# A change to a kernel

A Trainium2 kernel in raw Bass. Each change is traced through the code before it is run; then its result is given, and at the end why.

## The inputs

From the reference program:

~~~python
D_MODEL = 1024
BATCH = 1
SEQ = 1024
DEPTH = 1
POOL_WIDTH = D_MODEL // 2
POOL_GROUPS = 4
POOL_GROUP_DIM = POOL_WIDTH // POOL_GROUPS
POOL_WINDOWS = (2, 4, 8, 16)
N_HEADS = 8
HEAD_DIM = 64
ATTN_WIDTH = N_HEADS * HEAD_DIM
KV_DIM = HEAD_DIM
IDX_HEADS = 8
IDX_DIM = 64
TOPK_MAX = 256
ROPE_THETA = 500000.0
ROT_DIM = HEAD_DIM // 4
Q_BLOCK = 128
EPS = 1e-6
IN_SIZES = (
    POOL_WIDTH,
    POOL_WIDTH,
    ATTN_WIDTH,
    KV_DIM,
    KV_DIM,
    ATTN_WIDTH,
    IDX_HEADS * IDX_DIM,
    IDX_DIM,
    IDX_HEADS,
    D_MODEL,
    D_MODEL,
)
IN_WIDTH = 2 * POOL_WIDTH + 2 * ATTN_WIDTH + 2 * KV_DIM + IDX_HEADS * IDX_DIM + IDX_DIM + IDX_HEADS + 2 * D_MODEL
kernel_name = "hybrid_pool_dsa_gated_block"
_drawn_inputs = setup_inputs
def setup_inputs(seed: int = 0) -> dict:
    key = jax.random.key(seed)
    ks = jax.random.split(key, 16)
    f32 = jnp.float32
    x = jax.random.normal(ks[0], (BATCH, SEQ, D_MODEL), f32)
    c = jax.random.normal(ks[1], (BATCH, D_MODEL), f32)
    offsets = jax.random.randint(ks[2], (BATCH, 1), 0, 1024, dtype=jnp.int32)
    positions = offsets + jnp.arange(SEQ, dtype=jnp.int32)[None, :]
    w_ada = jax.random.normal(ks[3], (DEPTH, D_MODEL, 3 * D_MODEL), f32) * (0.5 * D_MODEL ** -0.5)
    b_ada = jax.random.normal(ks[4], (DEPTH, 3 * D_MODEL), f32) * 0.02
    norm_gain = 1.0 + 0.02 * jax.random.normal(ks[5], (DEPTH, D_MODEL), f32)
    w_in = jax.random.normal(ks[6], (DEPTH, D_MODEL, IN_WIDTH), f32) * D_MODEL ** -0.5
    w_pool_group = jax.random.normal(ks[7], (DEPTH, POOL_GROUPS, POOL_GROUP_DIM, POOL_GROUP_DIM), f32) * POOL_GROUP_DIM ** -0.5
    pool_scale = 1.0 + 0.02 * jax.random.normal(ks[8], (DEPTH, POOL_WIDTH), f32)
    q_norm_gain = 1.0 + 0.02 * jax.random.normal(ks[9], (DEPTH, HEAD_DIM), f32)
    k_norm_gain = 1.0 + 0.02 * jax.random.normal(ks[10], (DEPTH, HEAD_DIM), f32)
    w_branch_a = jax.random.normal(ks[11], (DEPTH, POOL_WIDTH, D_MODEL), f32) * POOL_WIDTH ** -0.5
    w_branch_b = jax.random.normal(ks[12], (DEPTH, ATTN_WIDTH, D_MODEL), f32) * ATTN_WIDTH ** -0.5
    w_out = jax.random.normal(ks[13], (DEPTH, D_MODEL, D_MODEL), f32) * D_MODEL ** -0.5
    return {"x": x, "c": c, "positions": positions, "w_ada": w_ada, "b_ada": b_ada,
            "norm_gain": norm_gain, "w_in": w_in, "w_pool_group": w_pool_group,
            "pool_scale": pool_scale, "q_norm_gain": q_norm_gain, "k_norm_gain": k_norm_gain,
            "w_branch_a": w_branch_a, "w_branch_b": w_branch_b, "w_out": w_out}
def setup_inputs(seed=0):
    import zlib
    import numpy as np
    out = dict(_drawn_inputs(seed))
    spreads = {}
    factors = {'b_ada': 6.435,
     'norm_gain': 8.0,
     'pool_scale': 8.0,
     'q_norm_gain': 8.0,
     'k_norm_gain': 8.0}
    for name, (base, spread) in spreads.items():
        noise = np.random.default_rng([zlib.crc32(name.encode()), seed]).standard_normal(out[name].shape)
        drawn = base * np.exp(spread * noise) if base else spread * noise
        out[name] = __import__('jax').numpy.asarray(drawn.astype(out[name].dtype))
    for name, factor in factors.items():
        out[name] = (out[name] * factor).astype(out[name].dtype)
    return out
~~~

## The kernel

This version passes the check below. Parts that the changes do not touch are left out, as marked.

~~~python
from contextlib import ExitStack
import numpy as np
import concourse.bass as bass
from concourse import mybir
F32, F32R, BF16, I32, U8 = (mybir.dt.float32, mybir.dt.float32r, mybir.dt.bfloat16, mybir.dt.int32, mybir.dt.uint8)
ACT, ALU, AX = mybir.ActivationFunctionType, mybir.AluOpType, mybir.AxisListType
P = 128
D = 1024
L = 1024
NT = L // P
KD = D // P
HALF = 512
H, HD = 8, 64
# ... lines 14 to 16 left out
TOPK = min(256, L // 4)
FREE_BLOCKS = TOPK // P
NSEL = NT - FREE_BLOCKS
EPS = 1e-6
GROUPS = 4
KA = 512 // P
CW = 256
# ... lines 24 to 31 left out
KR_KI, KR_WI, KR_K, KR_V, KR_W = 0, 64, 72, 136, 200
# ... lines 33 to 38 left out
def hybrid_layer(nc, x, c, positions, w_ada, b_ada, norm_gain, w_in, w_pool_group, pool_scale,
# ... lines 40 to 70 left out
    pieces_through = [sum(k // 4 for k, _ in chunks[:ci + 1]) for ci in range(len(chunks))]
    RAW = 2
    raw_ready, got = [], [0] * RAW
    for n, (ci, _) in enumerate(pieces):
# ... lines 75 to 78 left out
    MASK_UNIT = {8 + n: FREE_BLOCKS + n for n in range(NSEL)}
    assert max(MASK_UNIT) + 1 < 16 + WA_FIRST
    YB_STEP = dict(zip([48, 50, 52, 54, 56, 58, 61, 69], range(NT)))
    assert all(i >= max(H * b + 13, max(WA_STEP) + 1) for i, b in YB_STEP.items())
    assert len(YB_STEP) == NT and max(WA_STEP) < min(YB_STEP)
    pp_uses = []
    EARLY = [(0, 2), (0, 3), (1, 2), (1, 3)]
# ... lines 86 to 93 stand in the diff
    UNITS_B = [(i, m, f) for f in range(2) for i in range(2) for m in range(2)]
    UNITS_B += [(i, m, f) for i in range(2, 4) for f in range(2) for m in range(2)]
    WB_LAST = {max(n for n, unit in enumerate(UNITS_B) if unit[0] == i): i for i in range(4)}
    for kind, i in C_ORDER:
        pp_uses += [(kind, i, u) for u in range(4)]
# ... lines 99 to 119 left out
    pp_at = {use: n for n, use in enumerate(pp_uses)}
# ... lines 121 to 132 left out
    def chunk_done(ci):
        name = [k for k, v in name_of.items() if v == ci][0]
        kind, i = name if isinstance(name, tuple) else (name, 0)
        return max(pp_sig[n] for n, use in enumerate(pp_uses)
# ... lines 137 to 144 stand in the diff
    pt_uses += [(K_AFTER[h], "a") for h in K_AFTER]
    pt_uses += [(("qi", b, g), "a") for b in range(FREE_BLOCKS + 1, NT) for g in range(2)]
    pt_uses += [(("eqT", b), "a") for b in MASK_UNIT.values()]
# ... lines 148 to 159 left out
    pt_at, pt_done, na, nv = {}, [], 0, 0
    for n, (key, who) in enumerate(pt_uses):
        pt_at[key] = n
# ... lines 163 to 177 left out
    with ExitStack() as ctx:
        def alloc(stack, name, shape, dt=F32):
            return stack.enter_context(nc.sbuf_tensor(name, shape, dt))
        def sb(name, shape, dt=F32):
            return alloc(ctx, name, shape, dt)
        def sem(name):
            return ctx.enter_context(nc.semaphore(name))
# ... lines 185 to 196 left out
        shift = sb("shift", [P, 2 * KD])
        gmul = sb("gmul", [P, KD])
        rot_c = sb("rot_c", [P, NT, ROT])
        rot_s = sb("rot_s", [P, NT, ROT])
        ssx, rx, nx = sb("ssx", [P, NT]), sb("rx", [P, NT]), sb("nx", [P, NT])
        ssq, rq, nq = sb("ssq", [P, NT * H]), sb("rq", [P, NT * H]), sb("nq", [P, NT * H])
        ssk, rk, nk = sb("ssk", [P, NT]), sb("rk", [P, NT]), sb("nk", [P, NT])
# ... lines 204 to 221 left out
            sb(f"zone_{kib}".replace(".", "_"), [P, int(kib * 256)])
# ... lines 223 to 233 left out
        def tenants_start(s):
            return (alloc(s, "h_raw", [P, 4, HALF]), alloc(s, "wg_raw", [P, GROUPS, P]),
# ... lines 236 to 238 left out
                    alloc(s, "reduced", [P, 2, NT * NF]), alloc(s, "trig", [P, 2, NT * NF]))
        (h_raw, wg_raw, col_rows, pos_i, pos_f, gain_row, angle, turns, reduced, trig), score, y_row, gate_w = zone(
# ... lines 241 to 243 left out
            lambda s: alloc(s, "gate_w", [P, KD, HALF]))
        def tenants_first(s):
            return (alloc(s, "x_in", [P, NT, D]), alloc(s, "xT", [P, KD, HALF]), alloc(s, "ada_acc", [P, 2 * D]),
                    alloc(s, "kv_hi", [P, KD, KR_W], F32R), alloc(s, "kv_lo", [P, KD, KR_W], F32R))
        def tenants_a(s):
            kr = alloc(s, "kr", [P, NT, KR_W])
            kiT = alloc(s, "kiT", [P, 2, L], F32R)
            q = alloc(s, "q_all", [P, NT, H * HD])
            qiT = alloc(s, "qiT", [P, 2, H, P], F32R)
            qi = alloc(s, "qi", [P, NSEL, H * HD])
            qi_stk = alloc(s, "qi_stk", [P, H, 2 * HD], F32R)
# ... lines 255 to 264 stand in the diff
                ua, win = alloc(k, "ua", [P, 2, L]), alloc(k, "win", [P, 2, L])
            with ExitStack() as k:
                z_silu, mixed = alloc(k, "z_silu", [P, 2, L]), alloc(k, "mixed", [P, 2, HALF])
            with ExitStack() as k:
                bias, a_out = alloc(k, "bias", [P, bias_at(NT)], BF16), alloc(k, "a_out", [P, 2, HALF])
                eqT1 = alloc(k, "eqT1", [P, L], BF16)
            with ExitStack() as k:
# ... lines 272 to 281 left out
            with ExitStack() as k:
                junk = alloc(k, "junk", [P, 2, L], U8)
            with ExitStack() as k:
                eq, eqT0 = alloc(k, "eq", [P, 2, L], BF16), alloc(k, "eqT0", [P, L], BF16)
            with ExitStack() as k:
                gate, gate_acc = alloc(k, "gate", [P, D]), alloc(k, "gate_acc", [P, HALF])
            alloc(s, "zone_m", [P, 6 * 256])
# ... lines 289 to 295 stand in the diff
        logit, prob, pT, oT = att["logit"], att["prob"], att["pT"], att["oT"]
        pp = [ctx.enter_context(nc.psum_tensor(f"pp{i}", [P, 512], F32)) for i in range(2)]
        pt = [ctx.enter_context(nc.psum_tensor(f"pt{i}", [P, 512], F32)) for i in range(2)]
# ... lines 299 to 306 left out
        ada_in = [sem(f"ada_in{k}") for k in range(KD)]
# ... lines 308 to 310 left out
        dve_ready = sem("dve_ready")
        w_hi_done, w_lo_done = sem("w_hi_done"), sem("w_lo_done")
        pp_full, pp_free_a, pp_free_v = sem("pp_full"), sem("pp_free_a"), sem("pp_free_v")
        pt_full, pt_free_a, pt_free_v = sem("pt_full"), sem("pt_free_a"), sem("pt_free_v")
# ... lines 315 to 321 stand in the diff
        var_ready = sem("var_ready")
        q_scaled, q_roped = sem("q_scaled"), sem("q_roped")
# ... lines 324 to 348 left out
            if done[1]:
                eng.wait_ge(sem_v, done[1])
# ... lines 351 to 357 stand in the diff
            sp.dma_start(c_col[:], c.rearrange("a (p k) -> p (a k)", k=KD)).then_inc(c_in, 16)
            sp.dma_start(col_rows[0:8, :], norm_gain.rearrange("a (r p) -> (a r) p", p=P)).then_inc(cols_in, 16)
# ... lines 360 to 365 left out
            def load_piece(n):
                ci, p = pieces[n]
                if n >= RAW:
                    sp.wait_ge(w_lo_done, n - RAW + 1)
                for src, first, width, to in chunks[ci][1]:
                    view = src.rearrange("(k p) n -> p k n", p=P)
                    sp.dma_start(w_raw[:, n % RAW, :, to:to + width],
                                 view[:, 4 * p:4 * p + 4, first:first + width]).then_inc(raw_in[n % RAW], 16)
            def load_x(t):
                sp.dma_start(x_in[:, t, :], x[t * P:(t + 1) * P, :]).then_inc(x_tile_in[t], 16)
            load_piece(0)
            load_piece(1)
            for k in range(KD - 1):
                sp.dma_start(ada_w[:, k, :], ada[:, k, 0:2 * D]).then_inc(ada_in[k], 16)
# ... lines 380 to 391 stand in the diff
        def split_home(n):
            ci, p = pieces[n]
            width = sum(w for _, _, w, _ in chunks[ci][1])
            if ci == name_of["kv"]:
                return kv_hi[:, 4 * p:4 * p + 4, :], kv_lo[:, 4 * p:4 * p + 4, :], w_raw[:, n % RAW, :, 0:width]
            return (w_hi[:, slot(ci), 4 * p:4 * p + 4, 0:width], w_lo[:, slot(ci), 4 * p:4 * p + 4, 0:width],
                    w_raw[:, n % RAW, :, 0:width])
        def split_piece_hi(act, n):
            hi, _, raw = split_home(n)
            act.wait_ge(raw_in[n % RAW], raw_ready[n])
            nc.scalar.activation(hi, raw, ACT.Copy).then_inc(w_hi_done, 1)
        def split_piece_lo(pool, n):
            hi, lo, raw = split_home(n)
            pool.wait_ge(w_hi_done, n + 1)
            nc.gpsimd.tensor_tensor(lo, raw, hi.bitcast(F32), ALU.subtract).then_inc(w_lo_done, 1)
        def split_chunk_hi(act, ci):
            if ci >= len(chunks):
                return
            if ci >= 3:
                act.wait_ge(pp_full, chunk_done(ci - 2))
            for n, (cj, _) in enumerate(pieces):
                if cj == ci:
                    split_piece_hi(act, n)
        def split_chunk_lo(pool, ci):
            if ci >= len(chunks):
                return
            for n, (cj, _) in enumerate(pieces):
                if cj == ci:
                    split_piece_lo(pool, n)
        POOLED_ROUND = {("gb", 1, 0): 0, ("ua", 1, 1): 1, ("gb", 2, 1): 2, ("gb", 3, 1): 3}
        WB_AFTER = {HEADS + i: n for i, n in enumerate([1, 3, 0, 1, 3])}
# ... lines 423 to 431 stand in the diff
                n = pp_at[use]
                if pp_prev[n] is not None:
                    wait_done(pe, pp_done[pp_prev[n]], pp_free_a, pp_free_v)
                return pp[pp_bank[n]]
            def pt_claim(key):
                n = pt_at[key]
                if n >= 2:
                    wait_done(pe, pt_done[n - 2], pt_free_a, pt_free_v)
# ... lines 440 to 463 left out
            def yb_transposes(b):
# ... lines 465 to 468 left out
                last.then_inc(pt_full if b == NT - 1 else pp_full, 1)
            pe.wait_ge(consts, 1)
            pe.wait_ge(dve_ready, V_POS)
            o = pt_claim("cols")
            nc.tensor.transpose(o[:, 0:28], col_rows[:], ident[0:28, 0:28])
            nc.tensor.transpose(o[:, 32:32 + NT], pos_f[:], ident[0:NT, 0:NT]).then_inc(pt_full, 1)
            pe.wait_ge(rows_in, 32)
            o = pt_claim("gains")
            nc.tensor.matmul(o[:, 0:2 * HD], ones[0:1, :], gain_row[:], start=True, stop=True).then_inc(pt_full, 1)
# ... lines 478 to 487 stand in the diff
                last.then_inc(pt_full, 1)
            modulation = ps_claim("ada")
            def keep_warm(n):
                for _ in range(n):
                    nc.tensor.matmul(pp[1][:], ident_b[:], prefix[:, 0:512], start=True, stop=True)
            def ada_columns(k, first, end):
                for j in range(first, end):
                    nc.tensor.matmul(modulation[:, k * ADA_COLS + j:k * ADA_COLS + j + 1], ada_w[:, k, j * P:(j + 1) * P],
                                     c_silu[:, k:k + 1], start=True, stop=True)
# ... lines 497 to 510 stand in the diff
                pe.wait_ge(ada_sum, i + 1)
# ... lines 512 to 521 stand in the diff
                both = ps_claim(("kv2", f))
                o += [both[:, 0:HALF], both[:, HALF:2 * HALF]]
                for k in range(KD):
                    if f == 0 and k % 4 == 0:
                        pe.wait_ge(w_lo_done, k // 4 + 1)
                    if f == 1 and k + 2 < KD:
                        h_transposes(KD + k + 2)
                    pe.wait_ge(hT_hi_done, KD * f + k + 1)
                    if f == 0:
                        pe.wait_ge(hT_lo_v, k + 1)
                    elif k % 2 == 0:
                        pe.wait_ge(hT_lo_v, KD + k // 2 + 1)
                    else:
                        pe.wait_ge(hT_lo_p, (k + 1) // 2)
# ... lines 536 to 540 left out
            def rows_tile(kind, i, t, first=False):
                ci = name_of[(kind, i)]
                o = pp_claim((kind, i, t))
                for k in range(KD):
                    if first and k % 4 == 0:
                        pe.wait_ge(w_lo_done, pieces_through[ci - 1] + k // 4 + 1)
# ... lines 547 to 550 left out
                rows_tile("qi", i, t, first=t == 2)
# ... lines 552 to 555 left out
            def key_transposes(kind, s, f):
                pe.wait_ge(kst_ready, 1 if kind == "ki" else 2)
# ... lines 558 to 561 left out
                last.then_inc(pt_full, 1)
            def qi_transposes(b, groups=range(2)):
# ... lines 564 to 566 left out
                for g in groups:
# ... lines 568 to 571 left out
                    last.then_inc(pt_full, 1)
            def two_pass(o, q, kt_, n):
                for a in range(0, n, 512):
                    z = min(a + 512, n)
                    nc.tensor.matmul(o[:, a:z], q, kt_[:, 0, a:z], start=True, stop=False)
# ... lines 577 to 586 stand in the diff
                    last.then_inc(pp_full, 1)
            for i, t in LATE:
                rows_tile("qi", i, t)
                for key in QI_EXTRA.get((i, t), []):
                    if key[0] == "qi":
                        qi_transposes(FREE_BLOCKS, [key[2]])
                    else:
                        key_transposes(*key)
            step = Q_FIRST * KD
            for n in range(step):
                q_step(n)
            for b in range(FREE_BLOCKS, NT):
                pe.wait_ge(pt_free_a, pt_done[pt_at[("qi", b, 1)]][0])
                for h in range(H):
                    o = ps_claim(("idx", b, h))
                    two_pass(o, qiT[:, b % 2, h, :], kiT, keys(b)).then_inc(ps_full, 1)
                    if b == FREE_BLOCKS and h in K_AFTER:
# ... lines 604 to 610 stand in the diff
                for t in range(NT):
                    rows_tile("zb", i, t, first=t == 0)
            def channel_chunk(kind, i):
                ci = name_of[(kind, i)]
                pe.wait_ge(w_lo_done, pieces_through[ci])
# ... lines 616 to 620 left out
            for i in range(2):
                ci = name_of[("za", i)]
                pe.wait_ge(w_lo_done, pieces_through[ci])
# ... lines 624 to 634 left out
            def tie_transposes(b):
                pe.wait_ge(eq_ready, b - FREE_BLOCKS + 1)
# ... lines 637 to 639 left out
                last.then_inc(pt_full, 1)
            def tie_counts(b):
                pe.wait_ge(pt_free_a, pt_done[pt_at[("eqT", b)]][0])
                o = ps_claim(("cum", b))
                n = keys(b)
                for j in range(b + 1):
                    for a in range(0, n, 512):
                        z, lo = min(a + 512, n), max(a, j * P)
# ... lines 648 to 752 left out
            def gate_rows(g):
                pe.wait_ge(gate_sum, g + 1)
                o = pt_claim(("gate", g))
                nc.tensor.matmul(o[:], ones[:], gate_acc[:], start=True, stop=True).then_inc(pt_full, 1)
# ... lines 757 to 762 left out
            for i in range(4):
                ci = name_of[("wo", i)]
                pe.wait_ge(w_lo_done, pieces_through[ci])
# ... lines 766 to 778 left out
        def _(act):
            for t in range(NT // 2):
                act.dma_start(x_in[:, t, :], x[t * P:(t + 1) * P, :]).then_inc(x_tile_in[t], 16)
# ... lines 782 to 785 left out
            def pt_take(key):
                act.wait_ge(pt_full, pt_at[key] + 1)
                return pt[pt_at[key] % 2]
            def square(t):
                act.wait_ge(x_tile_in[t], 16)
                junk_x = (h_raw if t >= NT // 2 else xT)[:, 0:2, :].rearrange("p a q -> p (a q)")
                nc.scalar.activation(junk_x, x_in[:, t, :], ACT.Square, accum_out=ssx[:, t:t + 1]).then_inc(ssx_done, 1)
                act.drain()
            def sqrt_half(f):
                act.wait_ge(dve_ready, V_MEAN[f])
                nc.scalar.activation(rx[:, 4 * f:4 * f + 4], ssx[:, 4 * f:4 * f + 4], ACT.Sqrt).then_inc(sqrt_done, 1)
            def scale(t):
                nc.scalar.activation(x_in[:, t, :], x_in[:, t, :], ACT.Copy, scale=rx[:, t:t + 1]).then_inc(xn_done, 1)
            square(0)
            square(1)
            split_piece_hi(act, 0)
# ... lines 802 to 807 stand in the diff
                scale(t)
# ... lines 809 to 816 stand in the diff
                nc.scalar.activation(hT_hi[:, k, f * HALF:(f + 1) * HALF], h_raw[:, n % 4, :] if f else xT[:, k, :],
                                     ACT.Copy).then_inc(hT_hi_done, 1)
# ... lines 819 to 826 left out
            def pp_take(use):
                act.wait_ge(pp_full, pp_sig[pp_at[use]])
# ... lines 829 to 832 left out
            def yb_hi(b):
                o = pt_take(("yb", b)) if b == NT - 1 else pp_take(("yb", b))
                nc.scalar.activation(yT_hi[:, :, b * P:(b + 1) * P], o[:].rearrange("p (k q) -> p k q", q=P),
                                     ACT.Copy).then_inc(pt_free_a if b == NT - 1 else pp_free_a, 1)
            def kv_tiles(f):
                for t in range(4 * f, 4 * f + 2):
                    o = pp_take(("kv", 0, t))
                    nc.scalar.activation(kr[:, t, :], o[:, 0:KR_W], ACT.Copy).then_inc(pp_free_a, 1)
                act.wait_ge(ps_full, ps_value(("kv2", f)))
                o = ps[ps_at[("kv2", f)] % 2][:].rearrange("p (t w) -> p t w", t=2)
                nc.scalar.activation(kr[:, 4 * f + 2:4 * f + 4, :], o[:, :, 0:KR_W], ACT.Copy).then_inc(ps_free_a, 1)
            def qi_tile(i, t):
                o = pp_take(("qi", i, t))
                nc.scalar.activation(qi[:, t - FREE_BLOCKS, i * CW:(i + 1) * CW], o[:, 0:CW],
# ... lines 847 to 856 stand in the diff
            for n in range(KD + 1, 2 * KD):
                ht_hi(n)
# ... lines 859 to 861 left out
            def q_tile(i, t):
                o = pp_take(("q", i, t))
                nc.scalar.activation(q_all[:, t, i * CW:(i + 1) * CW], o[:, 0:CW], ACT.Copy).then_inc(pp_free_a, 1)
# ... lines 865 to 868 left out
            def qi_split_hi(b):
                n = b - FREE_BLOCKS
                act.wait_ge(qi_roped, n + 1)
                if n:
                    act.wait_ge(pt_full, pt_at[("qi", b - 1, 1)] + 1)
# ... lines 874 to 880 left out
            def zb_tile(i, t):
# ... lines 882 to 885 left out
                nc.scalar.activation(zb_out[:, s, :], o[:, 0:CW], ACT.Silu).then_inc(pp_free_a, 1)
                act.wait_ge(pp_free_a, pp_at[("zb", i, t)] + 1)
                act.dma_start(zb_dram[t * P:(t + 1) * P, i * CW:(i + 1) * CW], zb_out[:, s, :]).then_inc(zb_spilled[s], 16)
            for i, t in LATE:
                qi_tile(i, t)
                if (i, t) == (0, 6):
                    qi_split_hi(FREE_BLOCKS)
                for key in QI_EXTRA.get((i, t), []):
                    if key[0] == "qi":
                        qi_copies(FREE_BLOCKS, [key[2]])
                    else:
# ... lines 897 to 907 stand in the diff
                    if h == 0 and b + 1 < NT:
                        qi_split_hi(b + 1)
                    act.wait_ge(ps_full, ps_value(("idx", b, h)))
                    if n >= 2:
# ... lines 912 to 934 stand in the diff
            for s in range(4):
# ... lines 936 to 940 left out
            def gate_unit(kind, i, u):
# ... lines 942 to 944 left out
                nc.scalar.activation(stage[:, s, :], o[:], ACT.Sigmoid).then_inc(pp_free_a, 1)
                act.wait_ge(pp_free_a, pp_done[pp_at[(kind, i, u)]][0])
# ... lines 947 to 949 left out
            for kind, i in C_ORDER:
                for u, (m, f) in enumerate(UNITS):
                    if kind == "ua":
# ... lines 953 to 956 left out
                        nc.scalar.activation(ua[:, g % 2, f * HALF:(f + 1) * HALF], o[:], ACT.Copy).then_inc(pp_free_a, 1)
# ... lines 958 to 968 left out
            for i in range(2):
                for m in range(2):
# ... lines 971 to 976 left out
                    for f in range(2):
                        o = pp_take(("za", i, 2 * m + f))
                        nc.scalar.activation(z_silu[:, g % 2, f * HALF:(f + 1) * HALF], o[:], ACT.Silu).then_inc(pp_free_a, 1)
# ... lines 980 to 1126 left out
            def load_x(n):
# ... lines 1128 to 1130 left out
                act.dma_start(x_row[:, n % 4, :], x[t * P:(t + 1) * P, i * CW:(i + 1) * CW]).then_inc(x_row_in[n % 4], 16)
# ... lines 1132 to 1134 left out
            for n in range(4 * NT):
                i, t = n // NT, n % NT
                act.wait_ge(o_row_done, n + 1)
                act.dma_start(out[t * P:(t + 1) * P, i * CW:(i + 1) * CW], o_row[:, n % 4, :]).then_inc(stored[n % 4], 16)
# ... lines 1139 to 1149 left out
        def _(pool):
# ... lines 1151 to 1173 left out
            def ht_lo(n):
                k = n - KD
                pool.wait_ge(hT_hi_done, n + 1)
# ... lines 1177 to 1186 stand in the diff
            pool.wait_ge(wg_hi_done, 1)
            gp.tensor_tensor(wg_lo[:], wg_raw[:], wg_hi[:].bitcast(F32), ALU.subtract).then_inc(wg_lo_done, 1)
            def rope(v, t):
                cc = rot_c[:, t, :].unsqueeze(1).to_broadcast([P, H, ROT])
                ss = rot_s[:, t, :].unsqueeze(1).to_broadcast([P, H, ROT])
# ... lines 1192 to 1196 left out
            def qi_split_lo(b):
                n = b - FREE_BLOCKS
                pool.wait_ge(qi_hi, n + 1)
                nc.gpsimd.tensor_tensor(qi_stk[:, :, HD:2 * HD], qi[:, n, :].rearrange("p (h d) -> p h d", d=HD),
                                        qi_stk[:, :, 0:HD].bitcast(F32), ALU.subtract).then_inc(qi_lo, 1)
            def ya_rest(n):
# ... lines 1203 to 1205 left out
                nc.gpsimd.tensor_tensor(yT_lo[:, g, tok], z_silu[:, g % 2, tok], yT_hi[:, g, tok].bitcast(F32),
                                        ALU.subtract).then_inc(ya_lo, 1)
            pool.wait_ge(trig_done, 2)
            for n in range(NSEL):
                t = n + FREE_BLOCKS
                pool.wait_ge(pp_free_a, pp_at[("qi", 1, t)] + 1)
                rope(qi[:, n, :].rearrange("p (h d) -> p h d", d=HD), t).then_inc(qi_roped, 1)
# ... lines 1213 to 1217 left out
            def finish_query(t):
                pool.wait_ge(q_scaled, t + 1)
                rope(q_all[:, t, :].rearrange("p (h d) -> p h d", d=HD), t).then_inc(q_roped, 1)
                pool.wait_ge(q_roped, t + 1)
                pool.dma_start(q_dram[t * P:(t + 1) * P, :], q_all[:, t, :]).then_inc(q_spilled, 16)
            def causal_scores(b):
                pool.wait_ge(block_scored, b - FREE_BLOCKS + 1)
                own = slice(score_at(b) + b * P, score_at(b) + (b + 1) * P)
                gp.affine_select(out=score[:, own], in_=score[:, own], compare_op=ALU.is_ge, fill=MASKED, base=0,
                                 pattern=[[-1, P]], channel_multiplier=1).then_inc(masked, 1)
            for b in range(FREE_BLOCKS, NT):
                if b + 1 < NT:
# ... lines 1230 to 1243 stand in the diff
                pool.wait_ge(zb_spilled[s], 16 * 4)
            def window_mean(g):
                w = 2 << g
                pool.wait_ge(pp_free_a, pp_at[("ua", g // 2, 2 * (g % 2) + 1)] + 1)
# ... lines 1248 to 1260 left out
                gp.tensor_tensor(win[:, 0, :], other, ua[:, g % 2, :], ALU.subtract).then_inc(ua_used, 1)
            def pooled_low(g):
                pool.wait_ge(pooled_hi, g + 1)
                gp.tensor_tensor(yT_lo[:, g, :], win[:, 0, :], yT_hi[:, g, :].bitcast(F32), ALU.subtract).then_inc(pooled, 1)
# ... lines 1265 to 1278 left out
            for n in range(2 * GROUPS):
                g, f = n // 2, n % 2
                tok = slice(f * HALF, (f + 1) * HALF)
                pool.wait_ge(pp_free_a, pp_at[("mix", g // 2, 2 * (g % 2) + f)] + 1)
# ... lines 1283 to 1334 left out
        def _(dve):
# ... lines 1336 to 1345 left out
            v.tensor_copy(pos_col[:], pt[0][:, 32:32 + NT]).then_inc(pt_free_v, 1)
            dve.wait_ge(pt_full, pt_at["gains"] + 1)
            v.tensor_copy(gains[:], pt[1][:, 0:2 * HD]).then_inc(pt_free_v, 1)
            dve.drain()
            v.tensor_scalar(nx[:], pos_col[:], 0.0, None, ALU.add).then_inc(dve_ready, 1)
# ... lines 1351 to 1369 left out
            v.tensor_scalar(reduced[:], reduced[:], 3.1415925, -3.1415925, ALU.min, ALU.max).then_inc(dve_ready, 1)
            def rsqrt_step(y, mean, tmp):
                v.reciprocal(y, y)
                dve.drain()
                v.tensor_tensor(tmp, y, y, ALU.mult)
                dve.drain()
                v.tensor_tensor(tmp, tmp, mean, ALU.mult)
                dve.drain()
                v.tensor_scalar(tmp, tmp, -0.5, 1.5, ALU.mult, ALU.add)
                dve.drain()
                v.tensor_tensor(y, y, tmp, ALU.mult)
                dve.drain()
# ... lines 1382 to 1388 left out
            def mean_half(f):
                ts = slice(4 * f, 4 * f + 4)
                dve.wait_ge(ssx_done, NT if f else NT // 2)
                v.tensor_scalar(ssx[:, ts], ssx[:, ts], 1.0 / D, EPS, ALU.mult, ALU.add).then_inc(dve_ready, 1)
            def rsqrt_half(f):
                ts = slice(4 * f, 4 * f + 4)
# ... lines 1395 to 1400 stand in the diff
                dve.wait_ge(ada_in[k], 16)
                ada_product(k)
            v.tensor_scalar(col[:, 12 + KD:28], col[:, 12 + KD:28], 1.0, None, ALU.add)
            for i in range(4):
                dve.wait_ge(ada_end[i], 16)
                ada_product(KD - 1, slice(i * HALF, (i + 1) * HALF)).then_inc(ada_sum, 1)
# ... lines 1407 to 1414 left out
            def ht_lo(j):
                f, k = j // KD, j % KD
                tok = slice(f * HALF, (f + 1) * HALF)
                dve.wait_ge(hT_hi_done, j + 1)
                v.tensor_tensor(hT_lo[:, k, tok], h_raw[:, j % 4, :] if f else xT[:, k, :], hT_hi[:, k, tok].bitcast(F32),
                                ALU.subtract).then_inc(hT_lo_v, 1)
            for k in range(KD + 1):
                if k < KD:
                    if k == 0:
                        dve.wait_ge(pt_free_a, pt_done[pt_at[("h", KD - 1)]][0])
                    v.tensor_scalar(xT[:, k, :], xT[:, k, :], gmul[:, k:k + 1], shift[:, k:k + 1],
# ... lines 1426 to 1450 stand in the diff
            v.tensor_copy(rot_c[:, :, NF:ROT], cos)
# ... lines 1452 to 1454 left out
            v.tensor_copy(nq[:, 0:1], rx[:, 0:1]).then_inc(trig_done, 1)
            dve.wait_ge(wg_lo_done, 1)
            dve.wait_ge(pp_free_a, pp_at[("kv", 0, 5)] + 1)
            dve.wait_ge(ps_free_a, ps_done[ps_at[("kv2", 1)]][0])
            ki, kk, vv = kr[:, :, KR_KI:KR_KI + HD], kr[:, :, KR_K:KR_K + HD], kr[:, :, KR_V:KR_V + HD]
# ... lines 1460 to 1468 left out
            def stack_keys(u):
# ... lines 1470 to 1473 left out
                v.tensor_tensor(kst[:, 1, :, HD:2 * HD], u, kst[:, 0, :, HD:2 * HD].bitcast(F32),
                                ALU.subtract).then_inc(kst_ready, 1)
# ... lines 1476 to 1481 left out
            sq = score[:, 512:512 + NT * HD].rearrange("p (t d) -> p t d", d=HD)
# ... lines 1483 to 1486 left out
            v.tensor_scalar(ssk[:], ssk[:], 1.0 / HD, EPS, ALU.mult, ALU.add).then_inc(var_ready, 1)
            dve.wait_ge(sqrt_done, 3)
            rsqrt_step(rk[:], ssk[:], nk[:])
            v.tensor_tensor(kk, kk, rk[:].unsqueeze(2).to_broadcast([P, NT, HD]), ALU.mult)
            dve.drain()
            v.tensor_tensor(kk, kk, gains[:, HD:2 * HD].unsqueeze(1).to_broadcast([P, NT, HD]), ALU.mult)
            dve.drain()
# ... lines 1494 to 1502 stand in the diff
                s = score[:, score_at(b):score_at(b + 1)]
                for h in range(H):
                    n = (b - FREE_BLOCKS) * H + h
                    dve.wait_ge(ps_free_a, ps_done[ps_at[("idx", b, h)]][0])
                    w = w_idx[:, b, h:h + 1]
                    if h == 0:
                        ins = v.tensor_scalar(s, rel[:, n % 2, 0:keys(b)], w, None, ALU.mult)
                    else:
# ... lines 1511 to 1530 stand in the diff
                    b = n + FREE_BLOCKS
                    least = at_least if at_least is not None else cand[:, n:n + 1].bitcast(F32)
# ... lines 1533 to 1557 left out
            dve.sem_inc(bias_ready, 1)
            def mask_begin(b):
# ... lines 1560 to 1562 left out
                own = bias[:, bias_at(b):bias_at(b + 1)]
# ... lines 1564 to 1568 left out
            def mask_end(b):
# ... lines 1570 to 1572 left out
                ties, own = eq[:, b % 2, 0:keys(b)], bias[:, bias_at(b):bias_at(b + 1)]
# ... lines 1574 to 1706 left out
~~~

## The check

Each version is built for the chip and then run in the instruction-level simulator with its race detector on. The run must end, and the outputs must be finite and agree with the reference within bounds. A version can fail by a data race, a semaphore race, a deadlock, NaN or inf, wrong values, a read of memory that it has not written, or a refusal by the build. The simulator fills memory that was never written with NaN and refuses most reads of bytes that still belong to an earlier tile.

## Change 1, to the kernel above

~~~diff
--- before.py
+++ after.py
@@ -86,8 +86,9 @@
     LATE = [(0, 4), (0, 5), (0, 6), (0, 7), (1, 4), (1, 5), (1, 6), (1, 7)]
     pp_uses += [("kv", 0, 0), ("kv", 0, 1)] + [("qi", i, t) for i, t in EARLY]
     pp_uses += [("kv", 0, 4), ("kv", 0, 5)] + [("qi", i, t) for i, t in LATE]
-    for i in range(2):
-        pp_uses += [("q", i, t) for t in range(NT)]
+    Q_ORDER = [(0, 0), (0, 1), (1, 0), (1, 1)] + [(i, t) for t in range(2, NT) for i in range(2)]
+    Q_FIRST = 4
+    pp_uses += [("q", i, t) for i, t in Q_ORDER]
     for i in range(2):
         pp_uses += [("zb", i, t) for t in range(NT)]
     UNITS = [(m, f) for m in range(2) for f in range(2)]
@@ -137,8 +138,8 @@
                    if use[:2] == (kind, i) or (kind == "za" and use[:2] == ("mix", i)))
     pt_uses = [("cols", "v"), ("gains", "v")]
     pt_uses += [(("h", n), "a" if n < KD else "v") for n in range(2 * KD)]
-    QI_EXTRA = {(1, 4): [("ki", 0, 0)], (1, 5): [("ki", 0, 1)], (1, 6): [("ki", 1, 0), ("qi", FREE_BLOCKS, 0)],
-                (1, 7): [("ki", 1, 1), ("qi", FREE_BLOCKS, 1)]}
+    QI_EXTRA = {(0, 6): [("ki", 0, 0)], (0, 7): [("ki", 0, 1)], (1, 4): [("ki", 1, 0)],
+                (1, 5): [("ki", 1, 1), ("qi", FREE_BLOCKS, 0)], (1, 6): [("qi", FREE_BLOCKS, 1)]}
     K_AFTER = {1: ("k", 0, 0), 2: ("k", 0, 1), 3: ("k", 1, 0), 4: ("k", 1, 1)}
     for use in LATE:
         pt_uses += [(key, "a") for key in QI_EXTRA.get(use, [])]
@@ -255,10 +256,10 @@
             with ExitStack() as k:
                 kst = alloc(k, "kst", [P, 2, NT, P], F32R)
             with ExitStack() as k:
-                zb_out = alloc(k, "zb_out", [P, 4, CW])
+                zb_out, q_sq = alloc(k, "zb_out", [P, 4, CW]), alloc(k, "q_sq", [P, 2, H * HD])
             alloc(s, "zone_k", [P, 8 * 256])
             rel = alloc(s, "rel", [P, 2, L])
-            return q, qi, kiT, qi_stk, qiT, kr, kst, rel, zb_out
+            return q, qi, kiT, qi_stk, qiT, kr, kst, rel, zb_out, q_sq
         def tenants_c(s):
             yT_hi, yT_lo = alloc(s, "yT_hi", [P, KA, L], F32R), alloc(s, "yT_lo", [P, KA, L], F32R)
             with ExitStack() as k:
@@ -289,7 +290,7 @@
             return (yT_hi, yT_lo, ua, win, z_silu, mixed, bias, a_out, e_in, stage, eq, (eqT0, eqT1), m_raw, junk,
                     gate, gate_acc, x_row, o_row)
         (x_in, xT, ada_acc, kv_hi, kv_lo), ta, tc = zone(70.5, tenants_first, tenants_a, tenants_c)
-        q_all, qi, kiT, qi_stk, qiT, kr, kst, rel, zb_out = ta
+        q_all, qi, kiT, qi_stk, qiT, kr, kst, rel, zb_out, q_sq = ta
         (yT_hi, yT_lo, ua, win, z_silu, mixed, bias, a_out, e_in, stage, eq, eqT, m_raw, junk,
          gate, gate_acc, x_row, o_row) = tc
         q_row, z_row, q_stk, qT = att["q_row"], att["z_row"], att["q_stk"], att["qT"]
@@ -315,7 +316,7 @@
         ps_full, ps_free_a, ps_free_v = sem("ps_full"), sem("ps_free_a"), sem("ps_free_v")
         ada_sum = sem("ada_sum")
         c_silu_done, ssx_done, sqrt_done, trig_done = sem("c_silu_done"), sem("ssx_done"), sem("sqrt_done"), sem("trig_done")
-        xn_done, xn_done_v, h_raw_done = sem("xn_done"), sem("xn_done_v"), sem("h_raw_done")
+        xn_done, h_raw_done = sem("xn_done"), sem("h_raw_done")
         hT_hi_done, hT_lo_v, hT_lo_p = sem("hT_hi_done"), sem("hT_lo_v"), sem("hT_lo_p")
         wg_hi_done, wg_lo_done = sem("wg_hi_done"), sem("wg_lo_done")
         qi_roped, kst_ready = sem("qi_roped"), sem("kst_ready")
@@ -351,7 +352,7 @@
         V_POS, V_COL, V_SIN = 1, 2, 3
         V_MEAN, V_RSQRT = {0: 4, 1: 6}, {0: 5, 1: 7}
         ADA_COLS = 2 * D // P
-        ADA_PE = 2
+        ADA_PE = 1
         PARTS = ADA_PE + 1
         @block.sync
         def _(sp):
@@ -380,12 +381,12 @@
             for i in range(4):
                 ch = slice(i * HALF, (i + 1) * HALF)
                 sp.dma_start(ada_w[:, KD - 1, ch], ada[:, KD - 1, ch]).then_inc(ada_end[i], 16)
+            load_piece(2)
             load_x(4)
             load_x(5)
-            load_piece(2)
+            load_piece(3)
             load_x(6)
             load_x(7)
-            load_piece(3)
             sp.dma_start(wg_raw[:], w_group.rearrange("g c d -> c g d")).then_inc(group_in, 16)
             for n in range(4, len(pieces)):
                 load_piece(n)
@@ -423,9 +424,13 @@
         assert sum(WB_AFTER.values()) == 2 * KA
         GATE_LOADS = 5
         GATE_UNIT = NT + 5
-        Q_FIRST = 2
-        q_after = {(b, h): 2 if b < NT - 2 else 3 for b in range(FREE_BLOCKS, NT) for h in range(H)}
-        assert sum(q_after.values()) == (2 * NT - Q_FIRST) * KD
+        Q_STEPS = 2
+        assert Q_STEPS * NSEL * H == (2 * NT - Q_FIRST) * KD
+        SPLIT_BY_V = 4
+        NORM_AT = {(FREE_BLOCKS, 1): 0, (FREE_BLOCKS, 4): 1}
+        NORM_AT.update({(b, 2): b - 1 for b in range(FREE_BLOCKS + 1, NT)})
+        ROOT_AT = {(b, h + 1): t for (b, h), t in NORM_AT.items()}
+        SCALE_AT = {(b, h + 2): t for (b, h), t in NORM_AT.items()}
         @block.tensor
         def _(pe):
             def pp_claim(use):
@@ -478,10 +483,7 @@
             def h_transposes(n):
                 f, k = n // KD, n % KD
                 if k == 0:
-                    if f == 0:
-                        pe.wait_ge(xn_done, NT // 2)
-                    else:
-                        pe.wait_ge(xn_done_v, NT // 2)
+                    pe.wait_ge(xn_done, NT // 2 * (f + 1))
                 o = pt_claim(("h", n))
                 for j in range(4):
                     last = nc.tensor.transpose(o[:, j * P:(j + 1) * P], x_in[:, 4 * f + j, k * P:(k + 1) * P], ident[:])
@@ -497,14 +499,7 @@
             pe.wait_ge(c_silu_done, 1)
             pe.wait_ge(ada_in[0], 16)
             ada_columns(0, 0, ADA_COLS)
-            h_transposes(0)
-            h_transposes(1)
-            pe.wait_ge(ada_in[1], 16)
-            ada_columns(1, 0, ADA_COLS // 2)
-            h_transposes(2)
-            h_transposes(3)
-            ada_columns(1, ADA_COLS // 2, ADA_COLS)
-            for n in range(4, KD):
+            for n in range(KD):
                 h_transposes(n)
             keep_warm(12)
             for i in range(4):
@@ -512,10 +507,8 @@
                 for j in range(4 * i, 4 * i + 4):
                     last = nc.tensor.matmul(modulation[:, ADA_PE * ADA_COLS + j:ADA_PE * ADA_COLS + j + 1],
                                             ada_acc[:, j * P:(j + 1) * P], ones[:, 0:1], start=True, stop=True)
-                if i < 3:
-                    keep_warm(2)
             last.then_inc(ps_full, 1)
-            keep_warm(7)
+            keep_warm(4)
             def kv_half(f):
                 ci = name_of["kv"]
                 o = [pp_claim(("kv", 0, 4 * f)), pp_claim(("kv", 0, 4 * f + 1))]
@@ -577,10 +570,10 @@
                     last = nc.tensor.matmul(o[:, a:z], q, kt_[:, 1, a:z], start=False, stop=True)
                 return last
             def q_step(n):
-                i, t, k = n // (NT * KD), n // KD % NT, n % KD
+                (i, t), k = Q_ORDER[n // KD], n % KD
                 ci = name_of[("q", i)]
-                if t == 0 and k == 0:
-                    pe.wait_ge(w_lo_done, pieces_through[ci])
+                if t == 0 and k % 4 == 0:
+                    pe.wait_ge(w_lo_done, pieces_through[ci - 1] + k // 4 + 1)
                 o = pp_claim(("q", i, t)) if k == 0 else pp[pp_bank[pp_at[("q", i, t)]]]
                 last = rows_step(o, t, ci, k, CW)
                 if k == KD - 1:
@@ -604,7 +597,7 @@
                         key_transposes(*K_AFTER[h])
                     if h == 5 and b + 1 < NT:
                         qi_transposes(b + 1)
-                    for _ in range(q_after[(b, h)]):
+                    for _ in range(Q_STEPS):
                         q_step(step)
                         step += 1
             for i in range(2):
@@ -802,6 +795,8 @@
             square(2)
             split_piece_hi(act, 1)
             square(3)
+            act.wait_ge(dve_ready, V_SIN)
+            nc.scalar.activation(trig[:], reduced[:], ACT.Sin).then_inc(trig_done, 1)
             sqrt_half(0)
             act.wait_ge(dve_ready, V_RSQRT[0])
             for t in range(NT // 2):
@@ -809,8 +804,6 @@
             for n in range(KD):
                 o = pt_take(("h", n))
                 nc.scalar.activation(xT[:, n, :], o[:], ACT.Copy).then_inc(pt_free_a, 1)
-            act.wait_ge(dve_ready, V_SIN)
-            nc.scalar.activation(trig[:], reduced[:], ACT.Sin).then_inc(trig_done, 1)
             def ht_hi(n):
                 f, k = n // KD, n % KD
                 act.wait_ge(h_raw_done, n + 1)
@@ -847,10 +840,15 @@
                                      ACT.Copy).then_inc(pp_free_a, 1)
             kv_tiles(0)
             sqrt_half(1)
+            split_piece_hi(act, 4)
             qi_tile(0, 2)
-            split_piece_hi(act, 4)
+            act.wait_ge(dve_ready, V_RSQRT[1])
+            scale(4)
+            scale(5)
+            split_piece_hi(act, 5)
             qi_tile(0, 3)
-            split_piece_hi(act, 5)
+            scale(6)
+            scale(7)
             qi_tile(1, 2)
             ht_hi(KD)
             qi_tile(1, 3)
@@ -897,11 +895,16 @@
                         key_copy(*key)
                 if t == NT - 1:
                     split_chunk_hi(act, name_of[("qi", i)] + 2)
-            act.wait_ge(var_ready, 1)
-            nc.scalar.activation(rk[:], ssk[:], ACT.Sqrt).then_inc(sqrt_done, 1)
+                if (i, t) == (1, 4):
+                    act.wait_ge(var_ready, 1)
+                    nc.scalar.activation(rk[:], ssk[:], ACT.Sqrt).then_inc(sqrt_done, 1)
+            def query_root(t):
+                own = slice(t * H, (t + 1) * H)
+                act.wait_ge(var_ready, t + 2)
+                nc.scalar.activation(rq[:, own], ssq[:, own], ACT.Sqrt).then_inc(sqrt_done, 1)
             step = Q_FIRST * KD
-            for t in range(Q_FIRST):
-                q_tile(0, t)
+            for i, t in Q_ORDER[:Q_FIRST]:
+                q_tile(i, t)
             for b in range(FREE_BLOCKS, NT):
                 for h in range(H):
                     n = (b - FREE_BLOCKS) * H + h
@@ -912,23 +915,22 @@
                         act.wait_ge(rel_used, n - 1)
                     nc.scalar.activation(rel[:, n % 2, 0:keys(b)], ps[ps_at[("idx", b, h)] % 2][:, 0:keys(b)],
                                          ACT.Relu).then_inc(ps_free_a, 1)
+                    if (b, h) in ROOT_AT:
+                        query_root(ROOT_AT[b, h])
                     if b == FREE_BLOCKS and h in K_AFTER:
                         key_copy(*K_AFTER[h])
                     if h == 5 and b + 1 < NT:
                         qi_copies(b + 1)
-                    for _ in range(q_after[(b, h)]):
-                        step += 1
-                        if step % KD == 0:
-                            q_tile((step // KD - 1) // NT, (step // KD - 1) % NT)
-                            if step == NT * KD:
-                                split_chunk_hi(act, name_of[("q", 0)] + 2)
-            split_chunk_hi(act, name_of[("q", 1)] + 2)
+                    step += Q_STEPS
+                    if step % KD == 0:
+                        i, t = Q_ORDER[step // KD - 1]
+                        q_tile(i, t)
+                        if t == NT - 1:
+                            split_chunk_hi(act, name_of[("q", i)] + 2)
+            query_root(NT - 1)
             for i in range(2):
                 for t in range(NT):
                     zb_tile(i, t)
-                    if (i, t) == (0, 4):
-                        act.wait_ge(var_ready, 2)
-                        nc.scalar.activation(rq[:], ssq[:], ACT.Sqrt).then_inc(sqrt_done, 1)
                 split_chunk_hi(act, name_of[("zb", i)] + 2)
             act.wait_ge(q_spilled, 16 * NT)
             act.wait_ge(rel_used, NSEL * H)
@@ -1177,10 +1179,8 @@
                 tok = slice(HALF, 2 * HALF)
                 gp.tensor_tensor(hT_lo[:, k, tok], h_raw[:, n % 4, :], hT_hi[:, k, tok].bitcast(F32),
                                  ALU.subtract).then_inc(hT_lo_p, 1)
-            split_piece_lo(pool, 0)
-            split_piece_lo(pool, 1)
-            pool.wait_ge(hT_lo_v, 5)
-            for n in range(2, 6):
+            pool.wait_ge(dve_ready, V_RSQRT[1])
+            for n in range(SPLIT_BY_V, 6):
                 split_piece_lo(pool, n)
             for n in range(KD + 1, 2 * KD, 2):
                 ht_lo(n)
@@ -1230,14 +1230,14 @@
                     qi_split_lo(b + 1)
                 if b > FREE_BLOCKS:
                     causal_scores(b - 1)
-                if b == 5:
-                    split_chunk_lo(pool, name_of[("zb", 0)])
+                for t, at in SCALE_AT.items():
+                    if t[0] == b:
+                        finish_query(at)
+            split_chunk_lo(pool, name_of[("zb", 0)])
             causal_scores(NT - 1)
             split_chunk_lo(pool, name_of[("zb", 1)])
-            for t in range(NT):
-                finish_query(t)
-                if t == 4:
-                    split_chunk_lo(pool, name_of[("ua", 0)])
+            finish_query(NT - 1)
+            split_chunk_lo(pool, name_of[("ua", 0)])
             split_chunk_lo(pool, name_of[("gb", 0)])
             pool.wait_ge(q_spilled, 16 * NT)
             for s in range(4):
@@ -1395,6 +1395,12 @@
                 dve.wait_ge(sqrt_done, 2 if f else 1)
                 rsqrt_step(rx[:, ts], ssx[:, ts], nx[:, ts])
                 v.tensor_copy(nx[:, ts], rx[:, ts]).then_inc(dve_ready, 1)
+            def split_piece_v(n):
+                hi, lo, raw = split_home(n)
+                dve.wait_ge(w_hi_done, n + 1)
+                v.tensor_tensor(lo, raw, hi.bitcast(F32), ALU.subtract).then_inc(w_lo_done, 1)
+            split_piece_v(0)
+            split_piece_v(1)
             mean_half(0)
             rsqrt_half(0)
             for k in range(ADA_PE, KD - 1):
@@ -1426,25 +1432,25 @@
                                     ALU.mult, ALU.add).then_inc(h_raw_done, 1)
                 if k:
                     ht_lo(k - 1)
+                if k == KD - 1:
+                    split_piece_v(2)
+            split_piece_v(3)
             mean_half(1)
             rsqrt_half(1)
-            for t in range(NT // 2, NT):
-                v.tensor_scalar(x_in[:, t, :], x_in[:, t, :], rx[:, t:t + 1], None, ALU.mult).then_inc(xn_done_v, 1)
-            for n in range(KD, 2 * KD + 2):
-                if n < 2 * KD:
-                    k = n % KD
-                    dve.wait_ge(pt_full, pt_at[("h", n)] + 1)
-                    if n >= KD + 4:
-                        if n % 2 == 0:
-                            dve.wait_ge(hT_lo_v, KD + (n - KD - 4) // 2 + 1)
-                        else:
-                            dve.wait_ge(hT_lo_p, (n - KD - 5) // 2 + 1)
-                    v.tensor_scalar(h_raw[:, n % 4, :], pt[pt_at[("h", n)] % 2][:], gmul[:, k:k + 1], shift[:, k:k + 1],
-                                    ALU.mult, ALU.add).then_inc(h_raw_done, 1)
-                    dve.wait_ge(h_raw_done, n + 1)
-                    dve.sem_inc(pt_free_v, 1)
-                if n >= KD + 2 and n % 2 == 0:
-                    ht_lo(n - 2)
+            for n in range(KD, 2 * KD):
+                k = n % KD
+                dve.wait_ge(pt_full, pt_at[("h", n)] + 1)
+                if n >= KD + 4:
+                    if n % 2 == 0:
+                        dve.wait_ge(hT_lo_v, KD + (n - KD - 4) // 2 + 1)
+                    else:
+                        dve.wait_ge(hT_lo_p, (n - KD - 5) // 2 + 1)
+                v.tensor_scalar(h_raw[:, n % 4, :], pt[pt_at[("h", n)] % 2][:], gmul[:, k:k + 1], shift[:, k:k + 1],
+                                ALU.mult, ALU.add).then_inc(h_raw_done, 1)
+                dve.wait_ge(h_raw_done, n + 1)
+                dve.sem_inc(pt_free_v, 1)
+                if n % 2 == 0:
+                    ht_lo(n)
             dve.wait_ge(trig_done, 1)
             sin, cos = (trig[:, s, :].rearrange("p (t f) -> p t f", f=NF) for s in range(2))
             v.tensor_copy(rot_c[:, :, 0:NF], cos)
@@ -1494,9 +1500,23 @@
             rope_keys(kk)
             dve.wait_ge(pt_full, pt_at[("ki", 1, 1)] + 1)
             stack_keys(kk)
+            def norm_query(t):
+                dve.wait_ge(pp_free_a, pp_at[("q", 1, t)] + 1)
+                if t == 0:
+                    dve.wait_ge(pt_full, pt_at[("k", 1, 1)] + 1)
+                own = q_sq[:, t % 2, :]
+                v.tensor_tensor(own, q_all[:, t, :], q_all[:, t, :], ALU.mult)
+                dve.drain()
+                part = ssq[:, t * H:(t + 1) * H]
+                v.tensor_reduce(part, own.rearrange("p (h d) -> p h d", d=HD), AX.X, ALU.add)
+                dve.drain()
+                v.tensor_scalar(part, part, 1.0 / HD, EPS, ALU.mult, ALU.add).then_inc(var_ready, 1)
             def scale_query(t):
+                part = slice(t * H, (t + 1) * H)
+                dve.wait_ge(sqrt_done, t + 4)
+                rsqrt_step(rq[:, part], ssq[:, part], nq[:, part])
                 qv = q_all[:, t, :].rearrange("p (h d) -> p h d", d=HD)
-                v.tensor_tensor(qv, qv, rq[:, t * H:(t + 1) * H].unsqueeze(2).to_broadcast([P, H, HD]), ALU.mult)
+                v.tensor_tensor(qv, qv, rq[:, part].unsqueeze(2).to_broadcast([P, H, HD]), ALU.mult)
                 dve.drain()
                 v.tensor_tensor(qv, qv, gains[:, 0:HD].unsqueeze(1).to_broadcast([P, H, HD]), ALU.mult).then_inc(q_scaled, 1)
             for b in range(FREE_BLOCKS, NT):
@@ -1511,20 +1531,14 @@
                         dve.wait_ge(rel_used, n)
                         ins = v.scalar_tensor_tensor(s, rel[:, n % 2, 0:keys(b)], w, s, ALU.mult, ALU.add)
                     ins.then_inc(rel_used, 1)
+                    if (b, h) in NORM_AT:
+                        norm_query(NORM_AT[b, h])
+                    if (b, h) in SCALE_AT:
+                        scale_query(SCALE_AT[b, h])
                 dve.wait_ge(rel_used, (b - FREE_BLOCKS + 1) * H)
                 dve.sem_inc(block_scored, 1)
-            for t in range(NT):
-                dve.wait_ge(pp_free_a, pp_at[("q", 1, t)] + 1)
-                sq = rel[:, t % 2, 0:H * HD]
-                v.tensor_tensor(sq, q_all[:, t, :], q_all[:, t, :], ALU.mult)
-                dve.drain()
-                v.tensor_reduce(ssq[:, t * H:(t + 1) * H], sq.rearrange("p (h d) -> p h d", d=HD), AX.X, ALU.add)
-            dve.drain()
-            v.tensor_scalar(ssq[:], ssq[:], 1.0 / HD, EPS, ALU.mult, ALU.add).then_inc(var_ready, 1)
-            dve.wait_ge(sqrt_done, 4)
-            rsqrt_step(rq[:], ssq[:], nq[:])
-            for t in range(NT):
-                scale_query(t)
+            norm_query(NT - 1)
+            scale_query(NT - 1)
             dve.wait_ge(masked, NSEL)
             def count(at_least):
                 for n in range(NSEL):
~~~

### Trace

1. Hunks in order.
 - `Q_ORDER`, `Q_FIRST = 4`: order of the q uses of `pp`.
 - `QI_EXTRA`: key and qi transposes move earlier; `pt_uses` order follows.
 - `q_sq` [P,2,512] F32 joins `zb_out` in one sub-stack of `tenants_a`.
 - `xn_done_v` is removed; `ADA_PE` goes from 2 to 1.
 - sync: `load_piece(2)` and `load_piece(3)` come before x tiles 4 and 6.
 - `Q_STEPS = 2`, `SPLIT_BY_V`, `NORM_AT`, `ROOT_AT`, `SCALE_AT`.
 - PE: `h_transposes` waits, ada columns, `q_step`, keep_warm counts.
 - ACT: Sin moved, `scale(4..7)`, split order, the rk root moved, `query_root`, zone loop.
 - Pool: splits 0 to 3 go to DVE; `finish_query` moves into the score loop.
 - DVE: `split_piece_v`, no scaling of x, new `ht_lo` order, `norm_query`, `scale_query`.

2. Q counts. `Q_ORDER` holds 4 + 6·2 = 16 entries. NSEL = 8 − 2 = 6, so 2·6·8 = 96 and (16−4)·8 = 96; the assert holds. PE does 32 steps first, then 2 per (b,h). ACT reaches step%8==0 every 4 heads: at (2,3) entry 4 = (0,2), at (2,7) entry 5 = (1,2), at (3,3) (0,3), at (3,7) (1,3). So (1,t) is copied at (t,7), and (1,7) at (7,7).

3. norm times. `NORM_AT`: (2,1):0, (2,4):1, (3,2):2, (4,2):3, ..., (7,2):6, then 7 after the loop. Tile b−1 at (b,2) needs (1,b−1), copied by ACT at (b−1,7), earlier. For tiles 0 and 1, ACT copies all four before the loop. No cycle here.

4. Roots. ACT at (b,h+1) waits `var_ready >= t+2`. The key norm is the first increment, norm_query(0) the second; t+2 matches. DVE issues norm at (b,h), which needs idx (b,h) copied. ACT reaches h+1 after its relu, whose `rel_used` wait is n−1, already issued by DVE before. For t=0, DVE norm also waits `pt_full` for ("k",1,1), which PE issues after idx (2,4) through `K_AFTER[4]`. ACT at (2,2) calls `query_root(0)` after its relu for h=2 and before the copies of `K_AFTER[2]`.

5. Does that close a cycle? `K_AFTER` = {1: k00, 2: k01, 3: k10, 4: k11}. DVE at (2,1) runs `norm_query(0)`, waiting for `pt_full` at k11. PE must issue idx (2,2), (2,3), (2,4), then k11. ACT at (2,2) waits in `query_root(0)` for `var_ready >= 2`, which comes only from that `norm_query(0)`. PE for idx (2,4) needs a ps bank: `ps` has two (`% 2`), so idx (2,4) needs the relu of (2,2) done, which precedes the root: satisfied. PE k11 is issued after idx (2,4). Its pt slot: `pt_claim` needs the use two earlier released. Order in `pt_uses`: k00, k01, k10, k11 consecutively. k11 needs k01 copied (`pt_free_a`), done by `key_copy(*K_AFTER[2])` in ACT at (2,2), after `query_root(0)`.

6. The order in ACT's body is relu, then `if (b, h) in ROOT_AT: query_root(ROOT_AT[b, h])`, then `if b == FREE_BLOCKS and h in K_AFTER: key_copy(*K_AFTER[h])`. `ROOT_AT` maps (b,h+1), so (2,1) gives (2,2):0. ACT at h=2 sits at `var_ready >= 2` before copying k01. So PE's claim of k11 waits for n−2.

7. Test of n−2: is k11 two after k01? `pt_uses += [(K_AFTER[h], "a") for h in K_AFTER]` gives dict order 1,2,3,4, so indices p, p+1, p+2, p+3. `pt_claim` prints `if n >= 2: wait_done(pe, pt_done[n - 2], pt_free_a, pt_free_v)`. k11 at p+3 waits for p+1 = k01, whose reader is "a". `wait_done` counts `pt_free_a` up to and including k01's copy. The claim inside `key_transposes` is unprinted, but the bank is written there and `pt_claim` is the only printed path.

8. Also idx (2,4) precedes k11 on PE: it needs the relu of (2,2), fine. PE's `K_AFTER[3]` k10 claim needs k00 copied at (2,1), done. q steps: PE after (2,3) has done entry 4; the pp bank may need earlier q copies, all before the loop. So PE does reach the k11 claim and stops.

9. Could `var_ready` reach 2 otherwise? Increments shown: `v.tensor_scalar(ssk[:], ...).then_inc(var_ready, 1)` once, and norm_query's last op once per t. `norm_query(0)` is behind `if t == 0: dve.wait_ge(pt_full, pt_at[("k", 1, 1)] + 1)`. `pt_full` counts in use order, so k11's own transposes are required: PE signals one increment per use through `last.then_inc(pt_full, 1)`. Value pt_at+1 needs use p+3 itself. No other pt use follows earlier; qi(3) transposes come at h=5.

10. Is `key_transposes` for k blocked or shortened by the key wait? It waits `kst_ready` 2, from `stack_keys(kk)` before the DVE score loop: met. That does not alter step 5. Why the wait exists: `q_sq` shares the zone with `kst` (both at the same sub-stack base), and k11's transposes are the last read of `kst`. So the wait guards real memory, yet its place at (2,1) is too early.

11. Remaining places. DVE `split_piece_v(0..3)` and Pool 4, 5: `w_lo_done` is incremented by two engines; Pool waits `V_RSQRT[1]` = dve_ready 7, which follows `split_piece_v(3)` on DVE, whose completion is covered by later DVE work that waits on `sqrt_done`. ACT's `split_piece_hi(4)` follows `sqrt_half(1)`, and raw pieces load after `w_lo_done`, satisfied by DVE. `scale(4..7)` write `xn_done` 5..8 and PE awaits 8 for the second half. PE starts second-half transposes inside kv half 1, as before.

12. `ht_lo` for n even immediately follows its own `h_raw` write; it waits `hT_hi_done` n+1 from ACT, which waits `h_raw_done` n+1, already given. ACT's n=KD copy comes after `qi_tile(1,2)`, which PE issues before kv half 1 is needed. The rk root at (1,4) needs `var_ready` 1 from the key norm; ki copies at (0,6) to (1,5) partly follow it. DVE waits `pt_full` of ki11 before `stack_keys(kk)`, after the ssk norm, so the norm does not depend on it.

13. Weighing. The cycle of steps 5 to 9 is independent of timing: DVE at (2,1) waits for PE's k11; PE waits for ACT's copy of k01; ACT waits at (2,2) for DVE's `var_ready` 2. It precedes every later stage and lies in program order, so the forecast is that the three engines stop in the first selected block. The one dependence on an omitted line is that `key_transposes` claims through `pt_claim`.

Verdict before the run: it deadlocks (chance of passing: 4 in 100).

### Result

The version deadlocked.

~~~text
DeadlockException: Deadlock detected!
simulate(): machine quiescent with 35 timeline(s) still parked — deadlock:
  core 0 I-100: parked on SemWait { wait: SyncWait { sync_type: semaphore, id: 129, ant_name: Some("w_lo_done"), wait_mode: sem_ge_imm, wait_value: Some(11), wait_reg: None }, receive_overhead_ns: 0 }
  core 0 I-1063: parked on SemWait { wait: SyncWait { sync_type: semaphore, id: 134, ant_name: Some("pt_free_a"), wait_mode: sem_ge_imm, wait_value: Some(16), wait_reg: None }, receive_overhead_ns: 29 }
  core 0 I-6352: parked on SemWait { wait: SyncWait { sync_type: semaphore, id: 153, ant_name: Some("var_ready"), wait_mode: sem_ge_imm, wait_value: Some(2), wait_reg: None }, receive_overhead_ns: 8 }
~~~

## Trying a fix

Steps 5 to 9 found it: I-6352 is ACT's `var_ready` 2 in `query_root(0)`; I-1063, at `pt_free_a` 16, is likely PE's k11 claim; I-100 is `load_piece(12)`, downstream. The message is cut before DVE's entry. Tile 0 must move to (2,4), tile 1 to (2,5).

~~~diff
--- before.py
+++ after.py
@@ -428,5 +428,5 @@
         assert Q_STEPS * NSEL * H == (2 * NT - Q_FIRST) * KD
         SPLIT_BY_V = 4
-        NORM_AT = {(FREE_BLOCKS, 1): 0, (FREE_BLOCKS, 4): 1}
+        NORM_AT = {(FREE_BLOCKS, 4): 0, (FREE_BLOCKS, 5): 1}
         NORM_AT.update({(b, 2): b - 1 for b in range(FREE_BLOCKS + 1, NT)})
         ROOT_AT = {(b, h + 1): t for (b, h), t in NORM_AT.items()}
~~~

ACT now copies k01 at (2,2) and k11 at (2,4), both before `query_root(0)` at (2,5), so DVE's k11 wait at (2,4) can end. Roots fall at heads 5 and 6, scales at 6 and 7; tile order, counts and `q_sq` halves stay right. Root 1 may precede scale 0's wait, but ACT orders both increments. A later fault hidden by the deadlock is the main risk. Chance of passing: 77 in 100.

The patched version passed the check.

The run confirms that a later norm for tile 0 ends the ring, and this check found no second fault; the patched version was not run on a chip. By `pt_uses`, a `pt_free_a` of 16 counts eight `"h"`, four `"ki"` and the two block-2 `"qi"` uses, then k00 and k01, so I-1063 is PE's k11 claim, waiting for the copy of k01. The patch cures the fault and keeps the wait for k11. It gives up three heads of earliness for tile 0 and one for tile 1. On ACT, `key_copy(*K_AFTER[h])` before `query_root(ROOT_AT[b, h])` would also break the ring, with `NORM_AT` unchanged; that was not tried. So "must move to (2,4)" was too strong. Tile 0 at (2,2) would also do, by the printed order: its root would fall at (2,3), after ACT copies k01, and tile 1 could stay at (2,4). That was not tried either.

## Why change 1 failed

The rule comes from the code: a semaphore wait never ends when every increment that could satisfy it can come only after that wait, in its own engine's order or through waits on other engines. The wait guards real memory, since `q_sq` lies over `kst`.

The original squared queries in `rel` after the score loop, with no such wait. A chip would hang too (not run): its sequencers obey the same semaphores.

The trace in hindsight. The forecast was right, and by the real cause. Steps 5 to 7 decided it, with step 9 showing that nothing else raises `var_ready` to 2. Step 11 is false in "PE starts second-half transposes inside kv half 1": the loop there calls `h_transposes(KD + k + 2)`, so it begins at KD+2; KD and KD+1 are issued at lines left out. Step 7 rested on the left-out body of `key_transposes`; the parked `pt_free_a` wait settles that doubt. That `key_copy` increments `pt_free_a` also rested on left-out lines, so step 13 is false in "The one dependence on an omitted line"; the pass of the patched version fits that reading. Step 10's last read of `kst` is not printed; the patched version keeps the wait, so its run does not test that reading. Its "same sub-stack base" holds for the two sub-stacks, not for `q_sq`, which is allocated after `zb_out` and so lies over the later part of `kst`.

To carry over. When a change adds a wait, trace the awaited increment back through every wait that precedes it, bank claims on other engines included, and check that none of them needs work that can only follow the new wait.
